# A change to a kernel

A Trainium2 kernel in raw Bass. Each change is traced through the code before it is run; then its result is given, and at the end why.

## The inputs

From the reference program:

~~~python
D_MODEL = 1024
BATCH = 1
SEQ = 256
DEPTH = 1
HEAD_DIM = 64
N_HEADS = D_MODEL // HEAD_DIM
N_HEADS_MOBA = N_HEADS // 2
N_HEADS_DIL = N_HEADS - N_HEADS_MOBA
MOBA_BLOCK = 256
MOBA_TOPK = 3
Q_BLOCK = 128
DILATED_BRANCHES = ((128, 1), (512, 4), (2048, 16))
D_FF = ((8 * D_MODEL // 3 + 255) // 256) * 256
ROPE_THETA = 10000.0
RMS_EPS = 1e-6
NEG_INF = -1e30
ATTN_SCALE = 1.0 / math.sqrt(HEAD_DIM)
kernel_name = "hybrid_moba_dilated_parallel_heads"
_drawn_inputs = setup_inputs
def setup_inputs(seed: int = 0) -> dict:
    key = jax.random.key(seed)
    ks = jax.random.split(key, 12)
    f32 = jnp.float32
    x = jax.random.normal(ks[0], (BATCH, SEQ, D_MODEL), f32)
    attn_norm = 1.0 + 0.02 * jax.random.normal(ks[1], (D_MODEL,), f32)
    w_in = jax.random.normal(ks[2], (D_MODEL, 3 * D_MODEL), f32) * D_MODEL ** -0.5
    moba_out_norm = 1.0 + 0.02 * jax.random.normal(ks[3], (N_HEADS_MOBA * HEAD_DIM,), f32)
    dil_out_norm = 1.0 + 0.02 * jax.random.normal(ks[4], (N_HEADS_DIL * HEAD_DIM,), f32)
    w_out = jax.random.normal(ks[5], (D_MODEL, D_MODEL), f32) * D_MODEL ** -0.5
    ffn_norm = 1.0 + 0.02 * jax.random.normal(ks[6], (D_MODEL,), f32)
    w_gate = jax.random.normal(ks[7], (D_MODEL, D_FF), f32) * D_MODEL ** -0.5
    w_up = jax.random.normal(ks[8], (D_MODEL, D_FF), f32) * D_MODEL ** -0.5
    w_down = jax.random.normal(ks[9], (D_FF, D_MODEL), f32) * D_FF ** -0.5
    final_norm = 1.0 + 0.02 * jax.random.normal(ks[10], (D_MODEL,), f32)
    return {"x": x, "attn_norm": attn_norm, "w_in": w_in,
            "moba_out_norm": moba_out_norm, "dil_out_norm": dil_out_norm,
            "w_out": w_out, "ffn_norm": ffn_norm, "w_gate": w_gate,
            "w_up": w_up, "w_down": w_down, "final_norm": final_norm}
def setup_inputs(seed=0):
    import zlib
    import numpy as np
    out = dict(_drawn_inputs(seed))
    spreads = {}
    factors = {'moba_out_norm': 5.565, 'dil_out_norm': 5.325, 'ffn_norm': 4.907, 'final_norm': 2.935}
    for name, (base, spread) in spreads.items():
        noise = np.random.default_rng([zlib.crc32(name.encode()), seed]).standard_normal(out[name].shape)
        drawn = base * np.exp(spread * noise) if base else spread * noise
        out[name] = __import__('jax').numpy.asarray(drawn.astype(out[name].dtype))
    for name, factor in factors.items():
        out[name] = (out[name] * factor).astype(out[name].dtype)
    return out
~~~

## The kernel

This version passes the check below. Parts that the changes do not touch are left out, as marked.

~~~python
import concourse.bass as bass
from concourse import mybir
from contextlib import ExitStack
SEQ, D_MODEL, HEAD_DIM, D_FF = 256, 1024, 64, 2816
EPS = 1e-6
P = 128
SH = SEQ // P
KT = D_MODEL // P
NB = 512
GW = D_MODEL // 2
GH = GW // HEAD_DIM
HPAIRS = GH // 2
RING = 12
QUAD = 4
NQ = RING // QUAD
FC = 256
NCH = D_FF // FC
FT = FC // P
QKV_BLOCKS = 6 * KT
OUT_BLOCKS = KT * D_MODEL // NB
GU_BLOCKS = KT
DOWN_BLOCKS = FT * D_MODEL // NB
# ... lines 23 to 30 stand in the diff
C_END = C_MASK + 2 * MASK_W
# ... lines 32 to 72 stand in the diff
BANK6 = {item: n for n, item in enumerate(TURNS)}
def attention_tile(u_tile):
    u, r = u_tile // 2, u_tile % 2
# ... lines 76 to 83 stand in the diff
    with ctx:
        def sb(name, shape, dt=f32):
            return ctx.enter_context(nc.sbuf_tensor(name, shape, dt))
        def sem(name):
            return ctx.enter_context(nc.semaphore(name))
        raw = sb("raw", [P, RING, NB])
        w_hi = sb("w_hi", [P, RING, NB], f32r)
# ... lines 91 to 98 stand in the diff
        x_lo = sb("x_lo", [P, KT, SEQ], f32r)
        o_hi = sb("o_hi", [P, KT, SEQ], f32r)
        o_lo = sb("o_lo", [P, KT, SEQ], f32r)
        qk = sb("qk", [P, 2, SH, GW])
        rot = sb("rot", [P, 2, SH, GW])
        rope_a = sb("rope_a", [P, GW])
        rope_b = sb("rope_b", [P, GW])
        vals = sb("vals", [P, 2, SH, GW])
        qkT = sb("qkT", [P, 2, 2, HPAIRS, SEQ])
        probs = sb("probs", [P, 4, NB])
        probsT = sb("probsT", [P, 2, NB])
        o_sb = sb("o_sb", [P, 2, SH, GW])
        neg_max = sb("neg_max", [P, 2, SH, GH])
        sums = sb("sums", [P, 2, SH, GH])
        rsums = sb("rsums", [P, 2, SH, GH])
        junk = sb("junk", [P, D_MODEL], bf16)
        silu = sb("silu", [P, SH, FC])
        hid = sb("hid", [P, SH, FC])
        h_hi = sb("h_hi", [P, FT * SH, P], f32r)
        h_lo = sb("h_lo", [P, FT * SH, P], f32r)
        ssq = sb("ssq", [P, 10])
        ssq2 = sb("ssq2", [P, 10])
        msq = sb("msq", [P, 10])
        rstd = sb("rstd", [P, 10])
        neg_half = sb("neg_half", [P, 10])
        bank = [ctx.enter_context(nc.psum_tensor(f"bank{i}", [P, NB], f32)) for i in range(8)]
# ... lines 125 to 130 stand in the diff
        in_gout = sem("in_gout")
# ... lines 132 to 139 stand in the diff
        xt_lo = sem("xt_lo")
        taken = sem("taken")
        rope_mul = sem("rope_mul")
        rotated = sem("rotated")
        b6_full = sem("b6_full")
# ... lines 145 to 152 left out
        ot_lo = sem("ot_lo")
# ... lines 154 to 156 left out
        rstd_ready = sem("rstd_ready")
        res_done = sem("res_done")
# ... lines 159 to 162 left out
        ht_lo = sem("ht_lo")
        fin_ready = sem("fin_ready")
        out_sent = sem("out_sent")
        RSTD_ORDER = ["attn", "o00", "o01", "o10", "o11", "ffn", "final"]
        rstd_count = {n: i + 1 for i, n in enumerate(RSTD_ORDER)}
# ... lines 168 to 216 stand in the diff
                    sp.dma_start(out[0, s * P:(s + 1) * P, n * NB:(n + 1) * NB],
                                 xs[:, s, n * NB:(n + 1) * NB]).then_inc(out_sent, 16)
            sp.wait_ge(out_sent, 16 * 2 * SH)
        @block.tensor
        def _(pe):
            def three_pass(dst, a_hi, a_lo, slot, first, last):
                w1, w2 = w_hi[:, slot, :], w_lo[:, slot, :]
# ... lines 224 to 231 stand in the diff
                        kt = 2 * j + a
# ... lines 233 to 249 stand in the diff
                    for p in range(HPAIRS):
                        ins = pe.transpose(bank[6][:, p * P:(p + 1) * P], rot[:, qk_i, s, p * P:(p + 1) * P], ident)
                    ins.then_inc(b6_full, 1)
                elif kind == "score":
                    _, g, u = it
                    pe.wait_ge(b6_free, BANK6[("turn", g, 1, 1)] + 1)
# ... lines 256 to 259 left out
                    for i in range(NB // keys):
                        for r in range(2):
                            head = attention_tile(2 * u + r)[1][i]
                            rows = slice(64 * r, 64 * r + 64)
                            ins = pe.matmul(bank[4 + r][:, i * keys:(i + 1) * keys],
                                            qkT[rows, g, 0, head // 2, half * P:(half + 1) * P],
                                            qkT[rows, g, 1, head // 2, 0:keys], start=True, stop=True)
                    ins.then_inc(scored, 1)
                elif kind == "probs":
                    _, g, t = it
                    T = g * SC_TILES + t
                    pe.wait_ge(exp_done, T + 1)
# ... lines 272 to 274 left out
                    ins.then_inc(b6_full, 1)
                elif kind == "values":
# ... lines 277 to 279 left out
                    pe.wait_ge(b6_free, BANK6[("probs", g, t)] + 1)
                    if t == 0:
                        pe.wait_ge(taken, 2 * (3 * g + 2) + 2)
# ... lines 283 to 285 left out
                    for i, head in enumerate(heads):
                        for b in range(kb):
                            at = (i * kb + b) * P
                            ins = pe.matmul(bank[7][:, head * HEAD_DIM:(head + 1) * HEAD_DIM],
                                            probsT[:, T % 2, at:at + P],
                                            vals[:, g, b, head * HEAD_DIM:(head + 1) * HEAD_DIM],
                                            start=(b == 0), stop=(b == kb - 1))
                    ins.then_inc(valued, 1)
                elif kind == "oturn":
# ... lines 295 to 297 left out
                    for k in range(KT // 2):
                        ins = pe.transpose(bank[6][:, k * P:(k + 1) * P], o_sb[:, g, s, k * P:(k + 1) * P], ident)
                    ins.then_inc(b6_full, 1)
                elif kind == "ffnturn":
                    n = it[1]
# ... lines 303 to 346 stand in the diff
                ins.then_inc(blk_done, 1)
# ... lines 348 to 354 stand in the diff
                    for s in range(SH):
# ... lines 356 to 362 stand in the diff
                        pe.wait_ge(ht_lo, c + 1)
# ... lines 364 to 370 stand in the diff
                pe.wait_ge(hid_ready, c * 2)
                for k in range(KT):
# ... lines 373 to 405 stand in the diff
                if squared[0]:
# ... lines 407 to 420 stand in the diff
                    j = it[1]
                    g, w = j // 3, j % 3
                    act.wait_ge(blk_done, j * KT + KT)
                    act.wait_ge(rstd_ready, rstd_count["attn"])
                    for s in range(SH):
                        if w < 2:
                            if g:
                                act.wait_ge(rotated, w * 2 + s + 1)
                            dst = qk[:, w, s, :]
                        else:
                            dst = vals[:, g, s, :]
                        act.activation(dst, bank[2 * (j % 2) + s][:], ACT.Copy,
                                       scale=rstd[:, s:s + 1]).then_inc(taken, 1)
                elif kind == "turn":
                    _, g, qk_i, s = it
                    act.wait_ge(b6_full, BANK6[it] + 1)
                    act.activation(qkT[:, g, qk_i, :, s * P:(s + 1) * P],
                                   bank[6][:].rearrange("p (h s) -> p h s", h=HPAIRS), ACT.Copy,
                                   scale=1.0 if qk_i else HEAD_DIM ** -0.5).then_inc(b6_free, 1)
                elif kind == "score":
                    _, g, u = it
                    for t in (2 * u, 2 * u + 1):
                        half, heads, keys = attention_tile(t)
                        T = g * SC_TILES + t
                        act.wait_ge(max_ready, T + 1)
                        for i, head in enumerate(heads):
                            piece = probs[:, T % 4, i * keys:(i + 1) * keys]
                            ins = act.activation(piece, piece, ACT.Exp, bias=neg_max[:, g, half, head:head + 1],
                                                 scale=-1.0, accum_out=sums[:, g, half, head:head + 1])
                        ins.then_inc(exp_done, 1)
                elif kind == "probs" and it[2] % 2 == 0:
                    T = it[1] * SC_TILES + it[2]
                    act.wait_ge(b6_full, BANK6[it] + 1)
                    if T >= 2:
                        act.wait_ge(valued, T - 1)
                    act.activation(probsT[:, T % 2, :], bank[6][:], ACT.Copy).then_inc(b6_free, 1)
                elif kind == "oturn":
                    _, g, s = it
                    n = g * 2 + s
                    sum_squares(o_sb[:, g, s, :], GW, ssq[:, 2 + n:3 + n])
# ... lines 461 to 476 stand in the diff
                    item(it)
            def gated(c, done, first):
                act.wait_ge(blk_done, done)
                if first:
                    act.wait_ge(rstd_ready, rstd_count["ffn"])
                for s in range(SH):
                    if not first:
                        act.wait_ge(hid_ready, c * 2 + (s - 1))
                    act.activation(silu[:, s, :], bank[4 + s][:, 0:FC], ACT.Silu,
                                   scale=rstd[:, 6 + s:7 + s]).then_inc(silu_done, 1)
# ... lines 487 to 515 stand in the diff
            def split_lo(slot, ready):
                dve.wait_ge(hi_ready, ready)
                dve.tensor_tensor(w_lo[:, slot:slot + 2, :], raw[:, slot:slot + 2, :],
                                  w_hi[:, slot:slot + 2, :].bitcast(f32), ALU.subtract).then_inc(lo_ready, 1)
# ... lines 520 to 558 stand in the diff
                swapped = qk[:, w, s, :].rearrange("p (h a d) -> p h a d", h=GH, a=2)[:, :, ::-1, :]
                cos = tab[:, C_COS + s * HEAD_DIM:C_COS + (s + 1) * HEAD_DIM]
                sin = tab[:, C_SIN + s * HEAD_DIM:C_SIN + (s + 1) * HEAD_DIM]
                dve.wait_ge(taken, 2 * (3 * g + w) + s + 1)
                if n:
                    dve.wait_ge(rotated, n)
                dve.tensor_tensor(rope_a[:].rearrange("p (h d) -> p h d", h=GH), src,
                                  cos.unsqueeze(1).to_broadcast([P, GH, HEAD_DIM]), ALU.mult).then_inc(rope_mul, 1)
                dve.tensor_tensor(rope_b[:].rearrange("p (h a d) -> p h a d", h=GH, a=2), swapped,
                                  sin.rearrange("p (a d) -> p a d", a=2).unsqueeze(1)
                                  .to_broadcast([P, GH, 2, HEAD_DIM // 2]), ALU.mult).then_inc(rope_mul, 1)
                dve.wait_ge(rope_mul, 2 * n + 2)
                if g:
                    dve.wait_ge(b6_full, BANK6[("turn", 0, w, s)] + 1)
                dve.tensor_tensor(rot[:, w, s, :], rope_a[:], rope_b[:], ALU.add).then_inc(rotated, 1)
            def item(it):
                kind = it[0]
                if kind == "take" and it[1] % 3 < 2:
                    if it[1] == 0:
                        dve.wait_ge(in_tab, 16)
                    for s in range(SH):
                        rotate(it[1] // 3, it[1] % 3, s)
                elif kind == "score":
                    _, g, u = it
                    dve.wait_ge(scored, g * 3 + u + 1)
                    for t in (2 * u, 2 * u + 1):
# ... lines 585 to 596 left out
                        ins.then_inc(max_ready, 1)
                elif kind == "probs" and it[2] % 2:
                    T = it[1] * SC_TILES + it[2]
                    dve.wait_ge(b6_full, BANK6[it] + 1)
                    if T >= 2:
                        dve.wait_ge(valued, T - 1)
                    dve.tensor_copy(probsT[:, T % 2, :], bank[6][:]).then_inc(b6_free, 1)
                elif kind == "values" and it[2] in (1, SC_TILES - 1):
# ... lines 605 to 611 left out
                    dve.tensor_tensor(o_sb[:, g, half, :].rearrange("p (h d) -> p h d", h=GH),
                                      bank[7][:].rearrange("p (h d) -> p h d", h=GH),
                                      rsums[:, g, half, :].unsqueeze(2).to_broadcast([P, GH, HEAD_DIM]),
                                      ALU.mult).then_inc(o_ready, 1)
                elif kind == "oturn":
                    _, g, s = it
# ... lines 618 to 624 stand in the diff
                                      ALU.mult).then_inc(b6_free, 1)
                    dve.wait_ge(ot_hi, n + 1)
                    dve.tensor_tensor(o_lo[:, g * 4:g * 4 + 4, s * P:(s + 1) * P],
                                      scaled[:, n % 2, :].rearrange("p (k s) -> p k s", k=4),
                                      o_hi[:, g * 4:g * 4 + 4, s * P:(s + 1) * P].bitcast(f32),
                                      ALU.subtract).then_inc(ot_lo, 1)
                elif kind == "residual":
                    g, n = it[1] // 2, it[1] % 2
                    dve.wait_ge(blk_done, QKV_BLOCKS + 8 * g + 4 * n + 4)
                    for s in range(SH):
                        dve.wait_ge(rstd_ready, rstd_count[f"o{g}{s}"])
                        if g:
                            dve.wait_ge(res_done, 2 * n + s + 1)
                        cols = xs[:, s, n * NB:(n + 1) * NB]
# ... lines 639 to 650 stand in the diff
                for s in range(SH):
                    dve.wait_ge(silu_done, c * 2 + (s + 1))
                    dve.scalar_tensor_tensor(hid[:, s, :], bank[4 + s][:, FC:2 * FC], rstd[:, 6 + s:7 + s],
                                             silu[:, s, :], ALU.mult, ALU.mult).then_inc(hid_ready, 1)
            def hidden_lo(c):
                dve.wait_ge(ht_hi, c + 1)
# ... lines 657 to 690 stand in the diff
                                             ALU.mult, ALU.mult).then_inc(fin_ready, 1)
        @block.gpsimd
        def _(pool):
            pool.memset(neg_half[:], -0.5).then_inc(consts_ready, 1)
            pool.wait_ge(consts_ready, 1)
            made = [0]
            def link(ins):
                made[0] += 1
                ins.then_inc(msq_step, 1)
                pool.wait_ge(msq_step, made[0])
            def inverse_rms(cols, width, squares, parts):
                pool.wait_ge(sq_done, squares)
                c = slice(*cols)
                src = ssq[:, c]
                if parts == 2:
                    link(pool.tensor_tensor(ssq[:, c], ssq[:, c], ssq2[:, c], ALU.add))
                link(pool.tensor_scalar(msq[:, c], src, 1.0 / width, EPS, ALU.mult, ALU.add))
                pool.tensor_tensor(rstd[:, c], msq[:, c], neg_half[:, c], ALU.pow).then_inc(rstd_ready, 1)
            inverse_rms((0, 2), D_MODEL, 2, 1)
# ... lines 710 to 716 stand in the diff
    from concourse.bass_utils import run_bass_kernel_spmd
    table = np.zeros((P, C_END), np.float32)
    table[:, C_ID:C_ID + P] = np.eye(P)
    inv_freq = np.float32(10000.0) ** (-np.arange(0, HEAD_DIM, 2, dtype=np.float32) / np.float32(HEAD_DIM))
    ang = np.arange(SEQ, dtype=np.float32)[:, None] * inv_freq[None, :].astype(np.float32)
    half = HEAD_DIM // 2
    for s in range(SH):
        a = ang[s * P:(s + 1) * P]
        c0, s0 = C_COS + s * HEAD_DIM, C_SIN + s * HEAD_DIM
        table[:, c0:c0 + half] = table[:, c0 + half:c0 + HEAD_DIM] = np.cos(a)
        table[:, s0 + half:s0 + HEAD_DIM] = np.sin(a)
        table[:, s0:s0 + half] = -np.sin(a)
    t, k = np.arange(SEQ)[:, None], np.arange(SEQ)[None, :]
    rel = t - k
    seen = [(rel >= 0).astype(int), sum(((rel >= 0) & (rel <= w) & (rel % d == 0)).astype(int)
                                        for w, d in ((128, 1), (512, 4), (2048, 16)))]
    for g in range(2):
        m = np.where(seen[g] > 0, np.log(np.maximum(seen[g], 1)), -1e30).astype(np.float32)
        m0 = C_MASK + g * MASK_W
# ... lines 736 to 746 stand in the diff
    r = run_bass_kernel_spmd(nc, [arrays], core_ids=[0])
    return r.results[0]["out_0"]
~~~

## The check

Each version is built for the chip and then run in the instruction-level simulator with its race detector on. The run must end, and the outputs must be finite and agree with the reference within bounds. A version can fail by a data race, a semaphore race, a deadlock, NaN or inf, wrong values, a read of memory that it has not written, or a refusal by the build. The simulator fills memory that was never written with NaN and refuses most reads of bytes that still belong to an earlier tile.

## Change 1, to the kernel above

~~~diff
--- before.py
+++ after.py
@@ -23,8 +23,10 @@
 STEP_BLOCKS = GU_BLOCKS + DOWN_BLOCKS
 FFN0 = QKV_BLOCKS + OUT_BLOCKS
 STEP1 = FFN0 + GU_BLOCKS
+LAG = 4
 BLOCKS = FFN0 + NCH * STEP_BLOCKS
 PAIRS = BLOCKS // 2
+P0 = (STEP1 + RING - LAG) // 2
 SC_TILES = 6
 C_ID, C_COS, C_SIN, C_MASK = 0, P, P + SH * HEAD_DIM, P + 2 * SH * HEAD_DIM
 MASK_W = P + SEQ
@@ -32,41 +34,42 @@
 G_ATTN, G_MIX, G_FFN, G_END = 0, KT, 2 * KT, 3 * KT
 PLAN = {
     7: [("take", 0)],
-    11: [("turn", 0, 0, 0)],
-    12: [("turn", 0, 0, 1)],
+    12: [("turn", 0, 0, 0)],
+    14: [("turn", 0, 0, 1)],
     15: [("take", 1)],
-    19: [("turn", 0, 1, 0)],
-    20: [("turn", 0, 1, 1), ("score", 0, 0)],
-    22: [("score", 0, 1)],
-    23: [("take", 2), ("probs", 0, 0)],
-    24: [("probs", 0, 1), ("values", 0, 0)],
-    25: [("values", 0, 1), ("score", 0, 2)],
-    26: [("probs", 0, 2)],
-    27: [("probs", 0, 3), ("values", 0, 2)],
-    28: [("values", 0, 3)],
-    29: [("probs", 0, 4)],
-    30: [("probs", 0, 5), ("values", 0, 4)],
-    31: [("values", 0, 5), ("take", 3)],
-    33: [("oturn", 0, 0)],
-    35: [("turn", 1, 0, 0)],
-    36: [("turn", 1, 0, 1)],
-    38: [("oturn", 0, 1)],
-    39: [("take", 4)],
-    43: [("turn", 1, 1, 0)],
-    44: [("turn", 1, 1, 1), ("score", 1, 0)],
-    46: [("score", 1, 1)],
-    47: [("take", 5), ("probs", 1, 0)],
-    48: [("probs", 1, 1), ("values", 1, 0)],
-    49: [("values", 1, 1), ("score", 1, 2)],
-    50: [("probs", 1, 2)],
+    20: [("turn", 0, 1, 0)],
+    21: [("turn", 0, 1, 1)],
+    22: [("score", 0, 0)],
+    23: [("take", 2)],
+    24: [("score", 0, 1)],
+    25: [("probs", 0, 0)],
+    26: [("probs", 0, 1), ("values", 0, 0)],
+    27: [("values", 0, 1), ("score", 0, 2)],
+    28: [("probs", 0, 2)],
+    29: [("probs", 0, 3), ("values", 0, 2)],
+    30: [("values", 0, 3)],
+    31: [("probs", 0, 4), ("take", 3)],
+    32: [("probs", 0, 5), ("values", 0, 4)],
+    33: [("values", 0, 5)],
+    34: [("oturn", 0, 0)],
+    36: [("turn", 1, 0, 0)],
+    37: [("turn", 1, 0, 1)],
+    39: [("take", 4), ("oturn", 0, 1)],
+    44: [("turn", 1, 1, 0)],
+    45: [("turn", 1, 1, 1), ("score", 1, 0)],
+    47: [("score", 1, 1), ("take", 5)],
+    48: [("probs", 1, 0)],
+    49: [("probs", 1, 1), ("values", 1, 0)],
+    50: [("values", 1, 1), ("score", 1, 2), ("probs", 1, 2)],
     51: [("probs", 1, 3), ("values", 1, 2), ("residual", 0)],
-    52: [("values", 1, 3), ("probs", 1, 4), ("oturn", 1, 0)],
-    53: [("probs", 1, 5), ("values", 1, 4)],
-    54: [("values", 1, 5)],
-    55: [("residual", 1), ("oturn", 1, 1)],
+    52: [("values", 1, 3), ("oturn", 1, 0)],
+    53: [("probs", 1, 4)],
+    54: [("probs", 1, 5), ("values", 1, 4)],
+    55: [("values", 1, 5), ("residual", 1), ("oturn", 1, 1)],
     59: [("residual", 2)],
-    62: [("ffnturn", 0), ("ffnturn", 1)],
-    63: [("residual", 3), ("ffnturn", 2), ("ffnturn", 3)],
+    61: [("ffnturn", 0)],
+    62: [("ffnturn", 1)],
+    63: [("residual", 3)],
 }
 STEPS = [(i, item) for i in range(FFN0) for item in PLAN.get(i, [])]
 TURNS = [item for _, item in STEPS if item[0] in ("turn", "probs", "oturn")]
@@ -76,8 +79,7 @@
     if u == 0:
         return 0, [2 * i + r for i in range(4)], P
     return 1, [4 * (u - 1) + 2 * i + r for i in range(2)], SEQ
-def build(nc, x, w_in, w_out, w_gate, w_up, w_down, attn_norm, moba_norm, dil_norm, ffn_norm,
-          final_norm, table, out):
+def build(nc, x, x_turned, weights, gains, final_norm, table, out):
     f32, f32r, bf16 = mybir.dt.float32, mybir.dt.float32r, mybir.dt.bfloat16
     ALU, ACT = mybir.AluOpType, mybir.ActivationFunctionType
     ctx = ExitStack()
@@ -91,8 +93,8 @@
         w_lo = sb("w_lo", [P, RING, NB], f32r)
         xs = sb("xs", [P, SH, D_MODEL])
         tab = sb("tab", [P, C_END])
-        gain_rows = sb("gain_rows", [G_END, P])
         gain = sb("gain", [P, G_END])
+        xT = sb("xT", [P, KT, SEQ])
         gain_out = sb("gain_out", [P, D_MODEL])
         scaled = sb("scaled", [P, 2, NB])
         x_hi = sb("x_hi", [P, KT, SEQ], f32r)
@@ -125,6 +127,8 @@
         ident = tab[:, C_ID:C_ID + P]
         raw_full = [sem(f"raw_full{i}") for i in range(NQ)]
         in_x = [sem(f"in_x{s}") for s in range(SH)]
+        in_xT = [sem(f"in_xT{j}") for j in range(KT // 2)]
+        raw_first = sem("raw_first")
         in_gain = sem("in_gain")
         in_ident = sem("in_ident")
         in_tab = sem("in_tab")
@@ -132,8 +136,6 @@
         hi_ready = sem("hi_ready")
         lo_ready = sem("lo_ready")
         blk_done = sem("blk_done")
-        gain_pe = sem("gain_pe")
-        gain_ready = sem("gain_ready")
         xt_pe = sem("xt_pe")
         xt_gained = sem("xt_gained")
         xt_hi = sem("xt_hi")
@@ -168,49 +170,29 @@
         block = ctx.enter_context(nc.Block())
         @block.sync
         def _(sp):
-            sp.dma_start(xs[:, 0, :], x[0, 0:P, :]).then_inc(in_x[0], 16)
-            def quad(q, count, pieces):
-                if not isinstance(q, int) or q >= NQ:
-                    sp.wait_ge(lo_ready, count * 2 - 4)
-                pos = pieces[0]
-                for slot, cols, src in pieces[1]:
-                    sp.dma_start(raw[:, slot[0]:slot[1], cols[0]:cols[1]], src).then_inc(raw_full[pos], 16)
-            def rows(w, k0, k1, c0, width):
-                return w[k0 * P:k1 * P, c0:c0 + width].rearrange("(k p) n -> p k n", p=P)
-            for q in range(FFN0 // QUAD):
-                s0 = q % NQ * QUAD
-                if q < QKV_BLOCKS // QUAD:
-                    j, k0 = q // 2, q % 2 * QUAD
-                    w, c0 = w_in, (j % 3) * D_MODEL + (j // 3) * GW
-                else:
-                    t = q - QKV_BLOCKS // QUAD
-                    w, k0, c0 = w_out, t // 2 * QUAD, t % 2 * NB
-                quad(q, q, (q % NQ, [((s0 + 2 * h, s0 + 2 * h + 2), (0, NB),
-                                      rows(w, k0 + 2 * h, k0 + 2 * h + 2, c0, NB)) for h in range(2)]))
-                if q == 2:
-                    sp.dma_start(tab[:, P:C_END], table[:, P:C_END]).then_inc(in_tab, 16)
-                if q == 12:
-                    sp.dma_start(gain_out[:], final_norm.partition_broadcast(P)).then_inc(in_gout, 16)
-            def gate_up(c, q, count, pos):
-                for h in range(2):
-                    quad(q, count + h, (pos + h, [
-                        (((pos + h) * QUAD, (pos + h + 1) * QUAD), (g * FC, g * FC + FC),
-                         w[h * QUAD * P:(h + 1) * QUAD * P, bass.ds(c * FC, FC)]
-                         .rearrange("(k p) n -> p k n", p=P))
-                        for g, w in enumerate((w_gate, w_up))]))
-            def down(c, q, count, pos):
-                if not isinstance(q, int) or q >= NQ:
-                    sp.wait_ge(lo_ready, count * 2 - 4)
-                for t in range(FT):
-                    sp.dma_start(
-                        raw[:, pos * QUAD + 2 * t:pos * QUAD + 2 * t + 2, :].rearrange("p a n -> p (a n)"),
-                        w_down[bass.ds(c * FC + t * P, P), :]).then_inc(raw_full[pos], 16)
-            gate_up(0, FFN0 // QUAD, FFN0 // QUAD, 1)
-            with sp.Fori(1, NCH) as c:
-                gate_up(c, c, c * NQ + (STEP1 // QUAD - NQ), 0)
-                down(c - 1, c, c * NQ + (STEP1 // QUAD - NQ + 2), 2)
-            last = (BLOCKS - DOWN_BLOCKS) // QUAD
-            down(NCH - 1, last, last, 0)
+            def load_xT(j):
+                sp.dma_start(xT[:, 2 * j:2 * j + 2, :], x_turned[:, 2 * j:2 * j + 2, :]).then_inc(in_xT[j], 16)
+            def quad(q, pos):
+                sp.dma_start(raw[:, pos * QUAD:(pos + 1) * QUAD, :].rearrange("p b n -> p (b n)"),
+                             weights[bass.ds(q, 1), :, :].rearrange("q p n -> (q p) n")).then_inc(raw_full[pos], 16)
+            load_xT(0)
+            sp.dma_start(raw[:, 0:2, :].rearrange("p b n -> p (b n)"), weights[0, :, 0:2 * NB]).then_inc(raw_first, 16)
+            load_xT(1)
+            sp.dma_start(raw[:, 2:4, :].rearrange("p b n -> p (b n)"),
+                         weights[0, :, 2 * NB:4 * NB]).then_inc(raw_full[0], 16)
+            load_xT(2)
+            quad(1, 1)
+            load_xT(3)
+            quad(2, 2)
+            for s in range(SH):
+                sp.dma_start(xs[:, s, :], x[0, s * P:(s + 1) * P, :]).then_inc(in_x[s], 16)
+            with sp.Fori(1, BLOCKS // RING) as r:
+                for pos in range(NQ):
+                    sp.wait_ge(lo_ready, r * (RING // 2) + (2 * pos + 2 - RING // 2))
+                    quad(r * NQ + pos, pos)
+            for q in range(BLOCKS // RING * NQ, BLOCKS // QUAD):
+                sp.wait_ge(lo_ready, 2 * q - 4)
+                quad(q, q % NQ)
             for s in range(SH):
                 for n in range(2):
                     sp.wait_ge(fin_ready, 2 * s + n + 1)
@@ -224,8 +206,7 @@
                 pe.matmul(dst, a_hi, w1, start=first, stop=False)
                 pe.matmul(dst, a_hi, w2, start=False, stop=False)
                 return pe.matmul(dst, a_lo, w1, start=False, stop=last)
-            def x_turn(n):
-                j = n % 4
+            def x_turn(j):
                 dst = bank[4 + j]
                 for a in range(2):
                     for s in range(SH):
@@ -233,17 +214,12 @@
                         ins = pe.transpose(dst[:, a * SEQ + s * P:a * SEQ + (s + 1) * P],
                                            xs[:, s, kt * P:(kt + 1) * P], ident)
                 ins.then_inc(xt_pe, 1)
-            pe.wait_ge(in_ident, 16)
-            pe.wait_ge(in_gain, 16 * 4)
-            pe.transpose(bank[0][:, 0:G_END], gain_rows[:], tab[0:G_END, C_ID:C_ID + G_END]).then_inc(gain_pe, 1)
-            for s in range(SH):
-                pe.wait_ge(in_x[s], 16)
-            for n in range(4):
-                x_turn(n)
             def item(it):
                 kind = it[0]
                 if kind == "turn":
                     _, g, qk_i, s = it
+                    if it == TURNS[0]:
+                        pe.wait_ge(in_ident, 16)
                     pe.wait_ge(rotated, g * 4 + qk_i * 2 + s + 1)
                     if BANK6[it]:
                         pe.wait_ge(b6_free, BANK6[it])
@@ -303,44 +279,57 @@
                     pe.wait_ge(res_done, 6 + 2 * (n // 2))
                     if n == 2:
                         pe.wait_ge(b6_free, len(TURNS))
-                    x_turn(4 + n)
-            def proj_block(i):
-                if i % 2 == 0:
+                    x_turn(n)
+            def qkv_block(i):
+                j, k = i // KT, i % KT
+                if k % 2 == 0:
                     pe.wait_ge(lo_ready, i // 2 + 1)
-                if i < QKV_BLOCKS:
-                    j, k = i // KT, i % KT
-                    if j == 0 and k % 2 == 0:
-                        pe.wait_ge(xt_lo, k // 2 + 1)
-                    if j == 0 and k == 0:
-                        pe.wait_ge(gain_ready, 1)
-                    if j >= 2 and k == 0:
-                        pe.wait_ge(taken, 2 * (j - 2) + 2)
-                    a_hi, a_lo, b0, first, last = x_hi, x_lo, 2 * (j % 2), k == 0, k == KT - 1
-                else:
-                    t = i - QKV_BLOCKS
-                    g, n, kk = t // 8, t // 4 % 2, t % 4
-                    k = g * 4 + kk
-                    if t % 8 == 0:
-                        pe.wait_ge(ot_lo, 2 * g + 2)
-                    if kk == 0:
-                        if g == 0:
-                            pe.wait_ge(taken, 10 + 2 * n)
-                        else:
-                            pe.wait_ge(res_done, 2 * n + 2)
-                    a_hi, a_lo, b0, first, last = o_hi, o_lo, 2 * n, kk == 0, kk == 3
+                if j == 0:
+                    pe.wait_ge(xt_lo, k + 1)
+                if j >= 2 and k == 0:
+                    pe.wait_ge(taken, 2 * (j - 2) + 2)
                 for s in range(SH):
                     cols = slice(s * P, (s + 1) * P)
-                    ins = three_pass(bank[b0 + s][:], a_hi[:, k, cols], a_lo[:, k, cols], i % RING, first, last)
+                    ins = three_pass(bank[2 * (j % 2) + s][:], x_hi[:, k, cols], x_lo[:, k, cols], i % RING,
+                                     k == 0, k == KT - 1)
                 ins.then_inc(blk_done, 1)
-            for i in range(FFN0):
-                proj_block(i)
+            def out_block(i, s):
+                t = i - QKV_BLOCKS
+                g, n, kk = t // 8, t // 4 % 2, t % 4
+                if s == 0 and kk % 2 == 0:
+                    pe.wait_ge(lo_ready, i // 2 + 1)
+                if n == 0 and kk == 0:
+                    pe.wait_ge(ot_lo, 2 * g + s + 1)
+                if kk == 0:
+                    if g == 0:
+                        pe.wait_ge(taken, 8 + 2 * n + s + 1)
+                    else:
+                        pe.wait_ge(res_done, 2 * n + s + 1)
+                k, cols = g * 4 + kk, slice(s * P, (s + 1) * P)
+                ins = three_pass(bank[2 * n + s][:], o_hi[:, k, cols], o_lo[:, k, cols], i % RING, kk == 0, kk == 3)
+                if s == SH - 1:
+                    ins.then_inc(blk_done, 1)
+            for i in range(QKV_BLOCKS):
+                qkv_block(i)
                 for it in PLAN.get(i, []):
                     item(it)
+            for i in range(QKV_BLOCKS, QKV_BLOCKS + OUT_BLOCKS // 2):
+                for s in range(SH):
+                    out_block(i, s)
+                for it in PLAN.get(i, []):
+                    item(it)
+            for i in range(QKV_BLOCKS + OUT_BLOCKS // 2, FFN0, QUAD):
+                for s in range(SH):
+                    for b in range(QUAD):
+                        out_block(i + b, s)
+                        if s == SH - 1:
+                            for it in PLAN.get(i + b, []):
+                                item(it)
             def gate_up(pair0, k, slot, first_chunk):
                 if k % 2 == 0:
                     pe.wait_ge(lo_ready, pair0 + (k // 2 + 1))
                     if first_chunk:
-                        pe.wait_ge(xt_lo, 4 + k // 2 + 1)
+                        pe.wait_ge(xt_lo, KT + k // 2 + 1)
                 for s in range(SH):
                     cols = slice(s * P, (s + 1) * P)
                     ins = three_pass(bank[4 + s][:], x_hi[:, k, cols], x_lo[:, k, cols], slot, k == 0, k == KT - 1)
@@ -348,7 +337,7 @@
             def turn_hidden(c, c_is_zero):
                 pe.wait_ge(hid_ready, c * 2 + 2)
                 if c_is_zero:
-                    pe.wait_ge(xt_gained, 8)
+                    pe.wait_ge(xt_gained, 4)
                 else:
                     pe.wait_ge(ht_lo, c)
                 for t in range(FT):
@@ -356,7 +345,7 @@
                         ins = pe.transpose(bank[6][:, (t * SH + s) * P:(t * SH + s + 1) * P],
                                            hid[:, s, t * P:(t + 1) * P], ident)
                 ins.then_inc(ht_pe, 1)
-            def down(c, pair0, slot0, first, last):
+            def down(c, pair0, slot0, first):
                 for t in range(FT):
                     pe.wait_ge(lo_ready, pair0 + (t + 1))
                     if t == 0:
@@ -364,7 +353,7 @@
                     for n in range(2):
                         for s in range(SH):
                             ins = three_pass(bank[2 * n + s][:], h_hi[:, t * SH + s, :], h_lo[:, t * SH + s, :],
-                                             slot0 + 2 * t + n, first and t == 0, last and t == FT - 1)
+                                             slot0 + 2 * t + n, first and t == 0, False)
                         ins.then_inc(blk_done, 1)
             def step(c, first=False):
                 pair0 = c * (STEP_BLOCKS // 2) + (STEP1 - STEP_BLOCKS) // 2
@@ -373,33 +362,45 @@
                     gate_up(pair0, k, k, False)
                     if k == 1:
                         turn_hidden(c - 1, first)
-                down(c - 1, pair0 + GU_BLOCKS // 2, GU_BLOCKS, first, False)
+                down(c - 1, pair0 + GU_BLOCKS // 2, GU_BLOCKS, first)
             for k in range(KT):
                 gate_up(FFN0 // 2, k, (FFN0 + k) % RING, True)
+                if k == 1:
+                    item(("ffnturn", 2))
+                    item(("ffnturn", 3))
             pe.wait_ge(res_done, 8)
             step(1, first=True)
             with pe.Fori(2, NCH) as c:
                 step(c)
             turn_hidden(NCH - 1, False)
-            down(NCH - 1, (BLOCKS - DOWN_BLOCKS) // 2, 0, False, True)
+            pe.wait_ge(lo_ready, PAIRS)
+            pe.wait_ge(ht_lo, NCH)
+            for s in range(SH):
+                for n in range(2):
+                    for t in range(FT):
+                        ins = three_pass(bank[2 * n + s][:], h_hi[:, t * SH + s, :], h_lo[:, t * SH + s, :],
+                                         2 * t + n, False, t == FT - 1)
+                    ins.then_inc(blk_done, 1)
         @block.scalar
         def _(act):
+            act.dma_start(gain[:], gains[:, :]).then_inc(in_gain, 16)
             act.dma_start(tab[:, 0:P], table[:, 0:P]).then_inc(in_ident, 16)
-            for g0, vec in ((G_ATTN, attn_norm), (G_MIX, moba_norm), (G_MIX + 4, dil_norm), (G_FFN, ffn_norm)):
-                n = vec.shape[0] // P
-                act.dma_start(gain_rows[g0:g0 + n, :], vec.rearrange("(k p) -> k p", p=P)).then_inc(in_gain, 16)
-            act.dma_start(xs[:, 1, :], x[0, P:SEQ, :]).then_inc(in_x[1], 16)
+            act.dma_start(tab[:, P:C_END], table[:, P:C_END]).then_inc(in_tab, 16)
             def split_hi(slot, pos, quad_round, done):
-                act.wait_ge(raw_full[pos], quad_round)
+                if quad_round is not None:
+                    act.wait_ge(raw_full[pos], quad_round)
                 if done is not None:
                     act.wait_ge(blk_done, done)
                 act.activation(w_hi[:, slot:slot + 2, :], raw[:, slot:slot + 2, :], ACT.Copy).then_inc(hi_ready, 1)
             def split_pair(p):
                 q = p // 2
-                split_hi(2 * p % RING, q % NQ, 32 * (q // NQ + 1), 2 * p - 10 if p >= RING // 2 else None)
+                if p == 0:
+                    act.wait_ge(raw_first, 16)
+                split_hi(2 * p % RING, q % NQ, 16 * (q // NQ + 1) if p else None,
+                         2 * p - 10 if p >= RING // 2 else None)
             def xt_upper(n):
                 act.wait_ge(xt_gained, n + 1)
-                act.activation(x_hi[:, 2 * (n % 4):2 * (n % 4) + 2, :].rearrange("p k s -> p (k s)"),
+                act.activation(x_hi[:, 2 * n:2 * n + 2, :].rearrange("p k s -> p (k s)"),
                                scaled[:, n % 2, :], ACT.Copy).then_inc(xt_hi, 1)
             squared = [0]
             def sum_squares(src, width, dst):
@@ -407,14 +408,20 @@
                     act.wait_ge(sq_done, squared[0])
                 squared[0] += 1
                 act.activation(junk[:, 0:width], src, ACT.Square, accum_out=dst).then_inc(sq_done, 1)
-            split_pair(0)
-            for n in range(4):
-                xt_upper(n)
-                split_pair(n + 1)
+            act.wait_ge(in_gain, 16)
+            for n in range(KT // 2):
+                act.wait_ge(in_xT[n], 16)
+                for k in (2 * n, 2 * n + 1):
+                    act.activation(x_hi[:, k, :], xT[:, k, :], ACT.Copy,
+                                   scale=gain[:, G_ATTN + k:G_ATTN + k + 1]).then_inc(xt_hi, 1)
+                split_pair(n)
             for s in range(SH):
                 act.wait_ge(in_x[s], 16)
                 sum_squares(xs[:, s, :], D_MODEL, ssq[:, s:s + 1])
-            split_pair(5)
+            def residual_squares(n):
+                for s in range(SH):
+                    act.wait_ge(res_done, 4 + 2 * n + s + 1)
+                    sum_squares(xs[:, s, n * NB:(n + 1) * NB], NB, (ssq2 if n else ssq)[:, 6 + s:7 + s])
             def item(it):
                 kind = it[0]
                 if kind == "take":
@@ -461,16 +468,13 @@
                     act.wait_ge(b6_free, BANK6[it] + 1)
                     act.activation(o_hi[:, g * 4:g * 4 + 4, s * P:(s + 1) * P],
                                    scaled[:, n % 2, :].rearrange("p (k s) -> p k s", k=4), ACT.Copy).then_inc(ot_hi, 1)
-                elif kind == "residual" and it[1] >= 2:
-                    n = it[1] - 2
-                    for s in range(SH):
-                        act.wait_ge(res_done, 4 + 2 * n + s + 1)
-                        sum_squares(xs[:, s, n * NB:(n + 1) * NB], NB, (ssq2 if n else ssq)[:, 6 + s:7 + s])
+                elif kind == "residual" and it[1] == 2:
+                    residual_squares(0)
                 elif kind == "ffnturn":
-                    xt_upper(4 + it[1])
+                    xt_upper(it[1])
             for i in range(FFN0):
                 if i % 2:
-                    split_pair((i + 11) // 2)
+                    split_pair((i - 1 + RING - LAG) // 2)
                 for it in PLAN.get(i, []):
                     if it[0] == "oturn":
                         act.wait_ge(o_ready, it[1] * 2 + it[2] + 1)
@@ -487,29 +491,34 @@
             def hidden_hi(c):
                 act.wait_ge(ht_pe, c + 1)
                 act.activation(h_hi[:].rearrange("p a s -> p (a s)"), bank[6][:], ACT.Copy).then_inc(ht_hi, 1)
+            split_pair(36)
+            split_pair(37)
+            item(("ffnturn", 2))
+            item(("ffnturn", 3))
+            residual_squares(1)
             split_pair(38)
             split_pair(39)
-            split_pair(40)
+            act.dma_start(gain_out[:], final_norm.partition_broadcast(P)).then_inc(in_gout, 16)
             gated(0, STEP1, True)
-            split_pair(41)
             def step(c, pairs):
                 def split(m):
                     if m < pairs:
-                        split_hi(2 * m, m // 2, c * 32 + 32 * (STEP1 // RING + 1), c * STEP_BLOCKS + (FFN0 - 4 + 2 * m + 2))
+                        q = (P0 + m) // 2
+                        split_hi(2 * (P0 + m) % RING, q % NQ, c * 16 + 16 * (q // NQ),
+                                 c * STEP_BLOCKS + (2 * (P0 + m) - 10 - STEP_BLOCKS))
                 split(0)
                 hidden_hi(c - 1)
-                split(1)
-                split(2)
+                for m in range(1, 5):
+                    split(m)
                 gated(c, c * STEP_BLOCKS + (STEP1 - STEP_BLOCKS + GU_BLOCKS), False)
-                for m in range(3, 6):
-                    split(m)
+                split(5)
             with act.Fori(1, NCH - 1) as c:
                 step(c, 6)
-            step(NCH - 1, 2)
+            step(NCH - 1, 4)
             hidden_hi(NCH - 1)
-            for n in range(2):
-                for s in range(SH):
-                    act.wait_ge(res_done, 8 + 2 * n + s + 1)
+            for s in range(SH):
+                for n in range(2):
+                    act.wait_ge(res_done, 8 + 2 * s + n + 1)
                     sum_squares(xs[:, s, n * NB:(n + 1) * NB], NB, (ssq2 if n else ssq)[:, 8 + s:9 + s])
         @block.vector
         def _(dve):
@@ -520,39 +529,28 @@
             def split_pair(p):
                 split_lo(2 * p % RING, p + 1)
             def xt_scale(n):
-                col = (G_FFN if n >= 4 else G_ATTN) + 2 * (n % 4)
+                col = G_FFN + 2 * n
                 dve.wait_ge(xt_pe, n + 1)
-                if n in (4, 5):
-                    dve.wait_ge(ot_lo, n - 1)
-                elif n >= 2:
-                    dve.wait_ge(xt_lo, n - 1)
+                if n < 2:
+                    dve.wait_ge(ot_lo, n + 3)
+                else:
+                    dve.wait_ge(xt_lo, KT + n - 1)
                 dve.tensor_tensor(scaled[:, n % 2, :].rearrange("p (k s) -> p k s", k=2),
-                                  bank[4 + n % 4][:].rearrange("p (k s) -> p k s", k=2),
+                                  bank[4 + n][:].rearrange("p (k s) -> p k s", k=2),
                                   gain[:, col:col + 2].unsqueeze(2).to_broadcast([P, 2, SEQ]),
                                   ALU.mult).then_inc(xt_gained, 1)
             def xt_lower(n):
-                dst = slice(2 * (n % 4), 2 * (n % 4) + 2)
-                dve.wait_ge(xt_hi, n + 1)
+                dst = slice(2 * n, 2 * n + 2)
+                dve.wait_ge(xt_hi, KT + n + 1)
                 dve.tensor_tensor(x_lo[:, dst, :].rearrange("p k s -> p (k s)"), scaled[:, n % 2, :],
                                   x_hi[:, dst, :].bitcast(f32).rearrange("p k s -> p (k s)"),
                                   ALU.subtract).then_inc(xt_lo, 1)
-            dve.wait_ge(gain_pe, 1)
-            dve.tensor_copy(gain[:], bank[0][:, 0:G_END]).then_inc(gain_ready, 1)
-            dve.wait_ge(gain_ready, 1)
-            xt_scale(0)
-            split_pair(0)
-            xt_scale(1)
-            xt_lower(0)
-            split_pair(1)
-            xt_scale(2)
-            xt_lower(1)
-            split_pair(2)
-            xt_scale(3)
-            xt_lower(2)
-            split_pair(3)
-            xt_lower(3)
-            split_pair(4)
-            split_pair(5)
+            for n in range(KT // 2):
+                for k in (2 * n, 2 * n + 1):
+                    dve.wait_ge(xt_hi, k + 1)
+                    dve.scalar_tensor_tensor(x_lo[:, k, :], xT[:, k, :], gain[:, G_ATTN + k:G_ATTN + k + 1],
+                                             x_hi[:, k, :].bitcast(f32), ALU.mult, ALU.subtract).then_inc(xt_lo, 1)
+                split_pair(n)
             def rotate(g, w, s):
                 n = g * 4 + w * 2 + s
                 src = qk[:, w, s, :].rearrange("p (h d) -> p h d", h=GH)
@@ -618,7 +616,8 @@
                     n = g * 2 + s
                     col = G_MIX + 4 * g
                     dve.wait_ge(b6_full, BANK6[it] + 1)
-                    dve.wait_ge(*((ot_lo, n - 1) if n >= 2 else (xt_lo, n + 3)))
+                    if n >= 2:
+                        dve.wait_ge(ot_lo, n - 1)
                     dve.tensor_tensor(scaled[:, n % 2, :].rearrange("p (k s) -> p k s", k=4),
                                       bank[6][:].rearrange("p (k s) -> p k s", k=4),
                                       gain[:, col:col + 4].unsqueeze(2).to_broadcast([P, 4, P]),
@@ -639,12 +638,11 @@
                         dve.scalar_tensor_tensor(cols, bank[2 * n + s][:], rstd[:, 2 + 2 * g + s:3 + 2 * g + s], cols,
                                                  ALU.mult, ALU.add).then_inc(res_done, 1)
                 elif kind == "ffnturn":
-                    n = 4 + it[1]
-                    xt_scale(n)
-                    xt_lower(n)
+                    xt_scale(it[1])
+                    xt_lower(it[1])
             for i in range(FFN0):
                 if i % 2:
-                    split_pair((i + 11) // 2)
+                    split_pair((i - 1 + RING - LAG) // 2)
                 for it in PLAN.get(i, []):
                     item(it)
             def multiply(c):
@@ -657,34 +655,35 @@
                 dve.tensor_tensor(h_lo[:].rearrange("p a s -> p (a s)"), bank[6][:],
                                   h_hi[:].bitcast(f32).rearrange("p a s -> p (a s)"),
                                   ALU.subtract).then_inc(ht_lo, 1)
+            split_pair(36)
+            split_pair(37)
+            item(("ffnturn", 2))
+            item(("ffnturn", 3))
             split_pair(38)
             split_pair(39)
-            split_pair(40)
             multiply(0)
-            split_pair(41)
             def step(c, pairs):
                 def split(m):
                     if m < pairs:
-                        split_lo(2 * m, c * (STEP_BLOCKS // 2) + (STEP1 // 2 + m + 1))
+                        split_lo(2 * (P0 + m) % RING, c * (STEP_BLOCKS // 2) + (P0 + m + 1 - STEP_BLOCKS // 2))
                 split(0)
                 hidden_lo(c - 1)
-                split(1)
-                split(2)
+                for m in range(1, 5):
+                    split(m)
                 multiply(c)
-                for m in range(3, 6):
-                    split(m)
+                split(5)
             with dve.Fori(1, NCH - 1) as c:
                 step(c, 6)
-            step(NCH - 1, 2)
+            step(NCH - 1, 4)
             hidden_lo(NCH - 1)
-            dve.wait_ge(blk_done, BLOCKS)
-            for n in range(2):
-                for s in range(SH):
+            for s in range(SH):
+                for n in range(2):
                     cols = xs[:, s, n * NB:(n + 1) * NB]
+                    dve.wait_ge(blk_done, BLOCKS - 4 + 2 * s + n + 1)
                     dve.tensor_tensor(cols, bank[2 * n + s][:], cols, ALU.add).then_inc(res_done, 1)
             dve.wait_ge(in_gout, 16)
-            dve.wait_ge(rstd_ready, rstd_count["final"])
             for s in range(SH):
+                dve.wait_ge(rstd_ready, rstd_count["final"] + s)
                 for n in range(2):
                     cols = xs[:, s, n * NB:(n + 1) * NB]
                     dve.scalar_tensor_tensor(cols, cols, rstd[:, 8 + s:9 + s], gain_out[:, n * NB:(n + 1) * NB],
@@ -710,7 +709,8 @@
             for n in range(4):
                 inverse_rms((2 + n, 3 + n), GW, 3 + n, 1)
             inverse_rms((6, 8), D_MODEL, 10, 2)
-            inverse_rms((8, 10), D_MODEL, 14, 2)
+            for s in range(SH):
+                inverse_rms((8 + s, 9 + s), D_MODEL, 12 + 2 * s, 2)
 def kernel(**inputs):
     import numpy as np
     import concourse.bacc as bacc
@@ -736,11 +736,34 @@
         table[:, m0:m0 + P] = m[:P, :P]
         table[:, m0 + P:m0 + MASK_W] = m[P:, :]
     nc = bacc.Bacc("TRN2", target_bir_lowering=False, num_devices=1)
-    names = ["x", "w_in", "w_out", "w_gate", "w_up", "w_down", "attn_norm", "moba_out_norm",
-             "dil_out_norm", "ffn_norm", "final_norm"]
+    get = {n: np.ascontiguousarray(a) for n, a in inputs.items()}
+    def quads(w):
+        return [np.concatenate(list(w[i:i + QUAD]), axis=1) for i in range(0, len(w), QUAD)]
+    loads = []
+    for j in range(6):
+        c0 = (j % 3) * D_MODEL + (j // 3) * GW
+        loads += quads(get["w_in"][:, c0:c0 + NB].reshape(KT, P, NB))
+    for g in range(2):
+        for n in range(2):
+            loads += quads(get["w_out"][g * GW:(g + 1) * GW, n * NB:(n + 1) * NB].reshape(4, P, NB))
+    def gate_up(c):
+        cols = slice(c * FC, (c + 1) * FC)
+        return quads(np.concatenate([get["w_gate"][:, cols], get["w_up"][:, cols]], axis=1).reshape(KT, P, NB))
+    def down(c):
+        w = get["w_down"][c * FC:(c + 1) * FC].reshape(FT, P, 2, NB).transpose(0, 2, 1, 3)
+        return quads(w.reshape(FT * 2, P, NB))
+    loads += gate_up(0)
+    for c in range(1, NCH):
+        loads += gate_up(c) + down(c - 1)
+    loads += down(NCH - 1)
+    x = get["x"]
+    x_turned = x[0].T.reshape(KT, P, SEQ).transpose(1, 0, 2)
+    gains = np.concatenate([get[n].reshape(-1, P) for n in ("attn_norm", "moba_out_norm", "dil_out_norm",
+                                                            "ffn_norm")]).T
     arrays, args = {}, []
-    for name, a in [(n, np.ascontiguousarray(inputs[n])) for n in names] + [("table", table)]:
-        arrays[f"in_{name}"] = a
+    for name, a in (("x", x), ("x_turned", x_turned), ("weights", np.stack(loads)), ("gains", gains),
+                    ("final_norm", get["final_norm"]), ("table", table)):
+        a = arrays[f"in_{name}"] = np.ascontiguousarray(a)
         args.append(nc.dram_tensor(f"in_{name}", a.shape, mybir.dt.from_np(a.dtype), kind="ExternalInput").ap())
     args.append(nc.dram_tensor("out_0", (1, SEQ, D_MODEL), mybir.dt.float32, kind="ExternalOutput").ap())
     build(nc, *args)
~~~

### Trace

1. The diff, in order.
- Constants: LAG=4 and P0=(72+12-4)//2=40. PLAN is retimed; ffnturn 2 and 3 leave it, ffnturn 0 moves to 61 and ffnturn 1 to 62.
- Buffers and semaphores: `gain_rows`, `gain_pe` and `gain_ready` go. `xT`, `in_xT` and `raw_first` come.
- SP: one packed `weights` tensor is loaded by quads, in a loop over r.
- PE: no initial transposes. `qkv_block` and `out_block` replace `proj_block`, with s outside the blocks of each group of four in the last eight out blocks.
- ACT and DVE: x_hi/x_lo are built per k from xT. Splits run 8 blocks ahead, and the step splits are renumbered from P0.
- Pool: the final rstd is made per s. Host: packs weights, x_turned and gains.

2. Do the split pairs cover everything exactly once? The prologue gives 0..3. Odd i gives (i+7)/2, from 4 at i=1 to 35 at i=63. Then come 36..39, nine steps of six (40..93), and `step(NCH - 1, 4)` with 94..97. That is 98 pairs, equal to PAIRS=196//2.

3. Are the ring thresholds right?
- SP for q=3r+pos waits 6r+2pos-4=2q-4, the lo count through the pairs of quad q-3. The Fori covers q=3..47 and the tail q=48 waits 92.
- `raw_full` now counts 16 per quad. At c=1, m=0: pair 40, q=20, threshold 16+96=112=16*7. At c=1, m=2: q=21, 16+112=128=16*8. At c=2, m=0: q=23, 32+96=128.
- Done: 12+80-22=70=2*40-10, so blocks 68 and 69, which held slots 8 and 9, are finished.
- Pair 0 uses `raw_first`, and pair 1 uses the half that increments `raw_full[0]`; quad 3 reuses that semaphore only after lo_ready 2.

4. Does the packed order match the consumer? There are 12 QKV quads, then (g,n) quads for w_out as in t//8, t//4%2. Then gate_up(0), and gate_up(c) followed by down(c-1): 12+4+2+30+1=49 quads. Down is transposed to (t, n, p, col), which matches slot 2t+n. The final blocks 192..195 sit in slots 0..3 and wait PAIRS=98.

5. New operands: who writes xT and gain before they are read? ACT waits `in_gain` 16 and `in_xT[n]` 16. DVE reads both after `xt_hi` k+1, which ACT raises after those waits. `gains` is transposed to [128, 24], and G_FFN=16 agrees. `ident` is now awaited at TURNS[0], the first transpose. PE's xs read in ffnturn follows res_done, behind rstd and so behind ACT's in_x waits.

6. Late out blocks: for i=56, s=0 needs ot_lo 3 and res_done 1; s=1 needs 4 and 2. The oturn (1,1) was issued at 55, and residual 0 needs blk_done 52. For n=1, residual 1 needs blk_done 56. Residual 2 needs 60, reached after the s=1 pass of 56..59. No cycle appears.

7. ffnturn banks. `dst = bank[4 + j]`: ffnturn 0 fills bank 4, 1 fills bank 5, 2 bank 6, 3 bank 7. The first chunk's gate_up writes `bank[4 + s]`, so banks 4 and 5, with start=True at k=0. Question: has DVE read bank 5 in `xt_scale(1)` before PE overwrites it?
- In the version before, PE issued all four ffnturns first. The wait for n=2, `res_done` 6+2=8, was met by residual 3, which DVE placed after ffnturn 0 and 1 (item 62 before 63). That wait covered the reads of banks 4 and 5.
- Now ffnturn 2 comes inside the gate_up loop, `if k == 1:`. So gate_up k=0 and k=1 are issued before `res_done` 8 is awaited.

8. The remaining waits on PE between `x_turn(1)` and the write of bank 5:
- `x_turn(1)` is issued after block 62, s=1. Block 63, s=1 has kk=3: the lo_ready wait needs s==0, and the others need kk==0, so none applies.
- gate_up k=0 waits `lo_ready` 32+1=33. Pair 32 is split on DVE at i=57, before item 61.
- It then waits `xt_lo` KT+0+1=9. The prologue gives 8, and the ninth increment is `xt_lower(0)`.

9. DVE order: i=61 runs split 34, `xt_scale(0)`, `xt_lower(0)` (xt_lo becomes 9). Then i=62 runs `xt_scale(1)`, which reads `bank[4 + n]` = bank 5, and raises xt_gained 2 and later xt_lo 10. So xt_lo 9 is raised before the read of bank 5 in DVE's own order. PE released at 9 issues three matmuls into bank 4 for s=0, then three into bank 5 for s=1. The first wait that covers the read is `xt_lo` 10 at k=2, after four more accesses of bank 5's accumulation have begun.

10. Could another path close it? ACT's ffnturn 1 waits xt_gained 2, but PE waits on nothing of ACT's after that before k=0. `pe.wait_ge(res_done, 8)` stands after the whole gate_up loop. The PE queue orders its own writes, not a VectorE read. Bank 4 is covered by xt_lo 9; bank 5 is not. The Trainium skill's PSUM page says a TensorE write and a VectorE read of one bank and quadrant at the same time is a hardware error that must be guarded by a semaphore. Here the two are released by the same increment, and the overwrite could also destroy the transposed x before it is scaled.

11. Rest of the tail: banks 6 and 7 from ffnturn 2 and 3 are covered, since `turn_hidden` waits xt_gained 4, and bank 6 follows b6_free len(TURNS). `scaled` reuse is covered: xt_scale(0) waits ot_lo 3, and xt_scale(2) waits xt_lo 9. Squares count 2+4+4=10, then 12 and 14, matching Pool. The final blocks raise 193..196 in (s,n) order, as DVE waits. rstd waits are 7 and 8.

12. Weighing: the ring, packing and counts agree, and no deadlock shows on these lines. The missing order on bank 5 between `xt_scale(1)` and gate_up k=0, s=1 exists on every schedule, so the race detector should report it before any value comparison. The forecast is a data race on PSUM bank 5.

Verdict before the run: it fails with a data race (chance of passing: 6 in 100).

### Result

The version failed with a data race.

~~~text
PsumBankConflict: PSUM bank conflict (core 0): PE WRITE(bank5) and the earlier DVE READ(bank5) both use PSUM bank 5, partitions 0-31, and nothing orders them: the earlier instruction is DVE instruction #162 and engine PE is only synchronized with DVE instructions through #161.
Prior Instruction I-1756 : DVE TensorTensor wait:S[ot_lo]>=4 out=[dt.float32@scaled_set+512:[[1024, 128], [1, 512]]] in=[dt.float32@bank5_set:[[512, 128], [1, 512]], dt.float32@gain_set+18:[[24, 128], [1, 2], [0, 256]]] op=AluOpType.mult  update:S[xt_gained]++1
Current Instruction I-819 :  PE Matmult out=[dt.float32@bank5_set:[[512, 128], [1, 512]]] in=[dt.float32r@w_hi_set+2048:[[6144, 128], [1, 512]], dt.float32r@x_hi_set+128:[[2048, 128], [1, 128]]] start_tensor_calc=True stop_tensor_calc=False tile_size=(128, 128) tile_position=(0, 0) 
~~~

## Trying a fix

Step 9 of the trace found this. DVE instruction #162, with `ot_lo` at 4, is `xt_scale(1)`; the PE Matmult I-819, reading `x_hi_set+128`, is `gate_up` k=0, s=1. Its `xt_lo` wait reaches only DVE #161, so a wait for `xt_gained` 2 is missing.

~~~diff
--- before.py
+++ after.py
@@ -364,4 +364,5 @@
                         turn_hidden(c - 1, first)
                 down(c - 1, pair0 + GU_BLOCKS // 2, GU_BLOCKS, first)
+            pe.wait_ge(xt_gained, 2)
             for k in range(KT):
                 gate_up(FFN0 // 2, k, (FFN0 + k) % RING, True)
~~~

`xt_gained` is now raised only by `xt_scale`, so 2 means the reads of banks 4 and 5 are finished. `xt_scale(1)` needs `xt_pe` 2 and `ot_lo` 4, both raised by work that precedes the new wait, so no cycle appears. Increment 3 needs `xt_pe` 3, which follows the wait. Banks 6 and 7 keep `res_done` 8 and `b6_free`. The risk is a fault in the FFN loop or the tail, which the stopped run did not reach; their counts agree. Chance of passing: 90 in 100.

The patched version passed the check.

The run confirms that one wait for `xt_gained` 2, placed before the loop, cures the fault; the patched version was not run on a chip. The wait also holds back k=0, s=0, which writes bank 4 and was already covered by `xt_lo` 9. That gives up its possible overlap with `xt_scale(1)`, and the moved `ffnturn` 2 and 3 stay where the change put them.

## Why change 1 failed

Before the change, `ffnturn` 2 stood on PE ahead of the gate loop, and its wait for `res_done` 8 protected bank 5: DVE raised that count in residual 3, after both first ffnturns. The deciding rule is on the Trainium skill's PSUM page: two engines must not use one bank and quadrant unordered. That page says the chip raises `PSUM_COLLISION` and gives wrong data, so a chip that overlaps them is harmed too (not run).

The trace in hindsight. The forecast before the change was run was right, by the true cause. Steps 7 to 9 decided it.

Step 9 is false in "The first wait that covers the read is `xt_lo` 10 at k=2, after four more accesses": `ffnturn` 2 comes earlier, after k=1, and waits `res_done` 8. By then bank 5 has taken six matmuls, three for each of k=0 and k=1.

Step 10 is false in "released by the same increment": `xt_scale(1)` waits `xt_pe` 2 and `ot_lo` 4, while `xt_lo` 9 releases PE. Step 1 is off in a detail without consequence: `ffnturn` 1 does not move, since both plans have it at 62.

The failing result does not settle the ring and packing counts of steps 2 to 4; the patched version, which keeps those lines and passes, supports them in the simulator.

To carry over. When a change moves an instruction whose wait also protected other banks, list every bank that the instructions now ahead of it read or overwrite. For each, find a wait, direct or through a chain of waits, on an increment raised at or after the end of the last access by another engine to the same partitions' quadrants of that bank, since an earlier increment from the same engine does not cover it.
